# A change to a kernel

A Trainium2 kernel in raw Bass. Each change is traced through the code before it is run; then its result is given, and at the end why.

## The inputs

From the reference program:

~~~python
D_MODEL = 1024
BATCH = 1
SEQ = 512
DEPTH = 1
CHUNK = 64
MEM_LEN = 256
EPS = 1e-6
NEG = -1e30
FOX_HEAD_DIM = 64
D_FOX = 3 * D_MODEL // 4
FOX_HEADS = D_FOX // FOX_HEAD_DIM
Q_BLOCK = 128
D_S5 = 3 * D_MODEL // 4
S5_GROUP = 16
S5_GROUPS = D_S5 // S5_GROUP
S5_STATE = 64
D_MEM = D_MODEL // 2
MEM_HEADS = 4
MEM_HEAD_DIM = D_MEM // MEM_HEADS
N_BRANCH = 3
IN_SIZES = (D_FOX, D_FOX, D_FOX, FOX_HEADS, D_FOX,
            D_S5, D_S5,
            D_MEM, D_MEM,
            N_BRANCH * D_MODEL)
N_IN = sum(IN_SIZES)
DEPTH_2 = 2
HEAD_DIM = 64
A_Q_HEADS = 8
A_KV_HEADS = 2
B_GROUPS = ((128, 1), (512, 4), (2048, 16))
B_HEADS = 4
N_B = len(B_GROUPS)
D_FF = 4 * D_MODEL
GRID_W = 64
ROPE_THETA = 10000.0
A_Q_W = A_Q_HEADS * HEAD_DIM
A_KV_W = A_KV_HEADS * HEAD_DIM
B_W = B_HEADS * HEAD_DIM
IN_SIZES_2 = [A_Q_W, A_KV_W, A_KV_W] + [B_W] * (3 * N_B) + [D_MODEL, D_MODEL]
IN_W = sum(IN_SIZES_2)
IN_SPLITS = [int(v) for v in np.cumsum(IN_SIZES_2)[:-1]]
def setup_inputs(seed=0):
    out = dict(first_inputs(seed))
    for name, value in second_inputs(seed + 1).items():
        if name != "x":
            out[name + "_2"] = value
    return out
def setup_inputs(seed=0):
    import zlib
    import numpy as np
    out = dict(_drawn_inputs(seed))
    spreads = {}
    factors = {'g_norm': 8.0,
     'g_mem_norm': 8.0,
     'g_final': 2.84,
     'b_merge': 8.0,
     'lam_re': 64.0,
     'lam_im': 64.0,
     'log_step': 64.0,
     's5_b_re': 64.0,
     's5_b_im': 64.0,
     's5_c_re': 64.0,
     's5_c_im': 64.0,
     'b_glu': 8.0,
     'g_mix_2': 5.105,
     'q_norm_a_2': 8.0,
     'k_norm_a_2': 8.0,
     'q_norm_b_2': 8.0,
     'k_norm_b_2': 8.0}
    for name, (base, spread) in spreads.items():
        noise = np.random.default_rng([zlib.crc32(name.encode()), seed]).standard_normal(out[name].shape)
        drawn = base * np.exp(spread * noise) if base else spread * noise
        out[name] = __import__('jax').numpy.asarray(drawn.astype(out[name].dtype))
    for name, factor in factors.items():
        out[name] = (out[name] * factor).astype(out[name].dtype)
    return out
~~~

## The kernel

This version passes the check below. Parts that the changes do not touch are left out, as marked.

~~~python
import math
import numpy as np
import concourse.bass as bass
from concourse import mybir
F32 = mybir.dt.float32
F32R = mybir.dt.float32r
I32 = mybir.dt.int32
ALU = mybir.AluOpType
ACT = mybir.ActivationFunctionType
AX_X = mybir.AxisListType.X
P = 128
SEQ = 512
TT = SEQ // P
D = 1024
KD = D // P
EPS = 1e-6
NEG = -1e30
SLOTS = 3
# ... lines 19 to 21 left out
FOX_H, FOX_D, D_FOX = 12, 64, 768
# ... lines 23 to 26 left out
PARTS = G5 // G6
MEM, MEM_H, MEM_D = 256, 4, 128
O_Q, O_K, O_V, O_F, O_GF, O_U, O_GS, O_QM, O_GM, O_GL = (
# ... lines 30 to 44 left out
        self.sem = sem
# ... lines 46 to 48 left out
        self.K = K
# ... lines 50 to 72 left out
class Kit:
# ... lines 74 to 103 left out
    def slot(self, i):
# ... lines 105 to 139 left out
def load_weights(K, sp):
    for i, (src, _, _, _) in enumerate(K.slabs):
# ... lines 142 to 150 left out
        if len(src) == 1:
            sp.dma_start(K.slot(i), src[0]).then_inc(landed, 16)
        else:
            for s, part in enumerate(src):
                rows = slice(s * HD, (s + 1) * HD) if s < 2 else slice(0, P)
                blocks = slice(0, 4) if s < 2 else slice(4, 6)
                sp.dma_start(K.slot(i)[rows, blocks, :], part).then_inc(landed, 16)
def split_weights(K, pool):
    nc = K.nc
    hi_done, lo_done = K.sig("half_high"), K.sig("half_split")
    for j in range(len(K.half_at)):
# ... lines 162 to 166 left out
        raw = K.slot(i)[:, 2 * c:2 * c + 2, :] if i in K.deep else K.slot(i)[:, :, c * P:(c + 1) * P]
# ... lines 168 to 175 left out
def plan_slabs(K, T):
    halves = 0
    landed = [0] * SLOTS
    K.first = {}
    def add(name, w, rows, col0, cols, split=True, part=None, pairs=False, width=SLAB_W, below=None):
        nonlocal halves
        for c in range(0, cols, width):
            if part is not None and c // width != part:
                continue
            n = min(width, cols - c)
            cols_of = w[rows[0]:rows[1], col0 + c:col0 + c + n]
            if pairs:
                half = (rows[1] - rows[0]) // 2
                ap = [cols_of[s * half:(s + 1) * half].rearrange("(k d) n -> d k n", d=HD) for s in range(2)]
            else:
                ap = [cols_of.rearrange("(k p) n -> p k n", p=P)]
            deep = (rows[1] - rows[0]) // P
            if below is not None:
                ap.append(below[0][0:below[1], col0 + c:col0 + c + n].rearrange("(k p) n -> p k n", p=P))
                deep += below[1] // P
            slot = len(K.slabs) % SLOTS
            landed[slot] += len(ap)
            K.landings[len(K.slabs)] = landed[slot]
            K.first.setdefault(name, len(K.slabs))
            if split:
                K.half_of[len(K.slabs)] = halves
                K.position[(len(K.slabs), 0)], K.position[(len(K.slabs), 1)] = halves, halves + 1
                halves += 2
                if width == SEQ:
                    K.deep.add(len(K.slabs))
            K.slabs.append((ap, deep, n, split))
    K.ada_after = {}
    K.ada_order = []
    K.ada_slab = {}
# ... lines 210 to 215 left out
        last = len(K.slabs) - 1
        key = (last, 1) if K.slabs[last][3] else (last, None)
        K.ada_after[key] = len(K.slabs)
        K.ada_slab[len(K.slabs)] = (l, i)
        K.ada_order.append((l, i))
        K.done[len(K.slabs)] = (K.sig("ada_scaled").sem, l * 24 + i + 1)
        add(f"ada{l}{i}", T["w_ada_2"][l], (0, D), 0, 6 * D, False, part=i)
    w = T["w_in"][0]
    dm = (0, D)
# ... lines 225 to 233 stand in the diff
            ada(0)
    add("gf", w, dm, O_GF, 768)
    add("qm", w, dm, O_QM, 512)
    for i in range(2):
        add("mk", T["w_mem_kv"][0], dm, 0, 512, False, part=i)
        ada(0)
    for i in range(2):
        add("mv", T["w_mem_kv"][0], dm, 512, 512, False, part=i)
        if i < 1:
            ada(0)
    add("gm", w, dm, O_GM, 512)
    for mp in range(4):
        for b, (pw, rows) in enumerate((("w_proj_fox", 768), ("w_proj_s5", 768), ("w_proj_mem", 512))):
            add(f"merge{mp}{b}g", w, dm, O_GL + D * b, D, part=mp)
# ... lines 248 to 252 left out
    for i in range(4):
        add("out", T["w_out"][0], dm, 0, D, part=i)
        if i == 1:
            ada(0)
    for l in range(LAYERS):
# ... lines 258 to 261 left out
        for mp in range(4):
            add(f"m{l}{mp}ga", w2, dm, 3072, D, part=mp)
            add(f"m{l}{mp}gb", w2, dm, 4096, D, part=mp)
        for mp in range(4):
            add(f"m{l}{mp}p", T["w_branch_a_2"][l], (0, 512), 0, D, part=mp, pairs=True, below=(T["w_branch_b_2"][l], 256))
        for i in range(4):
            add(f"out{l}", T["w_out_2"][l], dm, 0, D, part=i)
            if l == 0 and i < 3:
                ada(0)
        for what, kg in FF_ORDER:
            for c in range(4):
                if what == 1:
                    add(f"ff1{l}{kg}{c}", T["w_ff1_2"][l], dm, 0, FF, part=4 * kg + c)
# ... lines 275 to 280 left out
    K.half_at = {h: key for key, h in K.position.items()}
    if n_ada != [24, 24] or K.ada_order != sorted(K.ada_order):
        raise ValueError(f"slabs of ada: {n_ada}")
def ada_scale(K, e, slab):
    l, i = K.ada_slab[slab]
    n = l * 24 + i
    w = K.slot(slab)
    K.slab_here(e, slab)
    for k in range(KD):
        ins = K.nc.scalar.activation(w[:, k, :], w[:, k, :], ACT.Copy, scale=K.c_act[:, k:k + 1])
    ins.then_inc(K.sig("ada_products").sem, 1)
def ada_add(K, e, slab):
# ... lines 293 to 297 left out
    K.nc.vector.tensor_reduce(K.ada_acc[:, n % 2, :], K.slot(slab).rearrange("p k n -> p n k"), AX_X, ALU.add
# ... lines 299 to 315 left out
def tiles_stage(K, tiles, banks, act=None, dve=None, act_on=None, after=None, entry=None, arriving=None, tensor_entry=None, act_lead=4,
                also=None, ahead=None, ada_bank=7, late=None, entry_at=None, waits=None, ada_lead=2, ada_lag=3):
    nc, ps = K.nc, K.ps
    made, taken, between = (K.sig(s) for s in ("tile_made", "tile_taken", "act_to_dve"))
    m0, t0, b0 = made.total, taken.total, between.total
    after = after or {}
# ... lines 322 to 346 left out
    with K.stage(entry, arriving[2] if arriving else tensor_entry) as block:
        @block.tensor
        def _(pe):
# ... lines 350 to 360 left out
            first = 0
            if arriving is not None:
                first = 2
# ... lines 364 to 372 left out
            for n, t in enumerate(tiles):
                if n < first:
# ... lines 375 to 434 left out
        K.close(scalar=between)
    n_ada = sum(len(x) for x in ada.values())
    K.sig("ada_taken").total += n_ada
    K.close(tensor=made, vector=taken)
    if n_ada:
        K.close(ada=K.sig("ada_taken"))
class Stream:
    def __init__(self, K, tiles, banks, take, arriving=None, also=None):
        self.K, self.tiles, self.banks, self.take_one = K, tiles, banks, take
# ... lines 444 to 455 left out
        K = self.K
# ... lines 457 to 476 left out
    def take(self, e, upto):
        while (self.took + 1) * self.size <= upto:
            n = self.took
            e.wait_ge(self.made.sem, self.m0 + n + 1)
            self.take_one(e, n, self.K.ps[:, self.banks[n], :]).then_inc(self.taken.sem, 1)
            self.took += 1
            if self.also is not None:
                self.also(e, n)
def products(bank, rows, cols, pairs, key):
    return [(bank, rows, cols, a, b, key, i == 0, i == len(pairs) - 1) for i, (a, b) in enumerate(pairs)]
def column_tiles(K, slab0, n_tiles, kt, rhs, n=SEQ, bank=0):
    out = []
    for m in range(n_tiles):
        s = slab0
        for _ in range(m // 2):
            s = K.next_slab(s)
        c = (m % 2) * P
        if K.slabs[s][3]:
            hi, lo = K.half(s, m % 2)
            rh, rl = rhs
            pairs = [p for k in range(kt) for p in ((hi[:, k, :], rh[:, k, 0:n]), (hi[:, k, :], rl[:, k, 0:n]),
                                                    (lo[:, k, :], rh[:, k, 0:n]))]
            out.append(products(bank, P, (0, n), pairs, (s, m % 2)))
        else:
            w = K.slot(s)
            out.append(products(bank, P, (0, n), [(w[:, k, c:c + P], rhs[:, k, 0:n]) for k in range(kt)], (s, None)))
    return out
# ... lines 504 to 513 left out
def add_square(K, e, x, n, sq):
    if n == 0:
        return K.nc.vector.tensor_tensor(K.sums, x, x, ALU.mult)
    ins = K.nc.vector.tensor_tensor(sq, x, x, ALU.mult)
# ... lines 518 to 520 left out
    return K.nc.vector.tensor_tensor(K.sums, K.sums, sq, ALU.add)
def norm_stage(K, src, gain, dst, shift, sums, last, twice=None, banks=(7, 6, 1)):
    nc, v, ps = K.nc, K.nc.vector, K.ps
    first, second, third = banks
# ... lines 525 to 534 left out
    tiles, outer = K.sig("tile_taken"), K.sig("outer_normed")
# ... lines 536 to 540 left out
    with K.stage(tensor_entry={}) as block:
        @block.tensor
        def _(pe):
# ... lines 544 to 581 left out
            spread_root(first, 4).then_inc(spread.sem, 1)
# ... lines 583 to 588 left out
        def _(e):
            e.wait_ge(turned.sem, t0 + 1)
            if twice is not None:
                nc.scalar.activation(nar[:, 3, :], ps[:, 2:6, 0], ACT.Sqrt, bias=K.eps_squared, scale=1.0 / D
                                     ).then_inc(root.sem, 1)
                e.wait_ge(turned.sem, t0 + 2)
                nc.scalar.activation(nar[:, 0, 2:4], ps[:, 6:8, 0], ACT.Sqrt, bias=K.eps[:, 0:1], scale=1.0 / D)
                nc.scalar.activation(nar[:, 0, 0:2], ps[:, 0:2, 0], ACT.Sqrt, bias=K.eps[:, 0:1], scale=1.0 / D
                                     ).then_inc(root.sem, 1)
            else:
                nc.scalar.activation(nar[:, 3, :], ps[:, 2:6, 0], ACT.Sqrt, bias=K.eps[:, 0:1], scale=1.0 / D
                                     ).then_inc(root.sem, 1)
            def round_up(k):
                e.wait_ge(scaled.sem, s0 + k + 1)
                nc.scalar.activation(dst[0][:, k, :], tmp[:, k % 2, :], ACT.Identity, bias=shift[:, k:k + 1]
                                     ).then_inc(high.sem, 1)
            for k in range(KD):
                round_up(k)
                if k == 1 and twice is not None:
                    e.wait_ge(spread.sem, w0 + 2)
                    nc.scalar.activation(outer_rstd[:, :], ps[:, second, :], ACT.Copy).then_inc(copied.sem, 1)
        @block.vector
        def _(e):
# ... lines 612 to 616 left out
            def low_part(k):
                e.wait_ge(high.sem, h0 + k + 1)
                v.scalar_tensor_tensor(dst[1][:, k, :], tmp[:, k % 2, :], shift[:, k:k + 1], dst[0][:, k, :].bitcast(F32),
                                       ALU.add, ALU.subtract).then_inc(low.sem, 1)
            e.wait_ge(spread.sem, w0 + 1)
            for k in range(KD):
                if k >= 2:
                    e.wait_ge(low.sem, l0 + k - 1)
                v.scalar_tensor_tensor(tmp[:, k % 2, :], src[:, k, :], gain[:, k:k + 1],
                                       ps[:, first, :], ALU.mult, ALU.mult).then_inc(scaled.sem, 1)
# ... lines 627 to 644 left out
    K.close(tensor=spread)
    before = dict(K.last)
    K.close(scalar=high, vector=low)
    if twice is not None:
        outer.total += 1
        K.close(vector=outer)
    return low, l0, before, 1
def attention_stage(K, steps, probs, turned, first_slab, stream=None, paces=None):
    nc, ps = K.nc, K.ps
# ... lines 654 to 705 left out
    with K.stage() as block:
# ... lines 707 to 769 left out
        def _(e):
            for i in range(U + LAG + 1):
                if stream is not None:
                    stream.take(e, paces[i])
# ... lines 774 to 784 left out
                if stream is not None:
                    stream.take(e, paces[i + 1] if GROUPS == 1 else (paces[i] + paces[i + 1]) // 2)
                j = i - LAG
                if 0 <= j < U:
# ... lines 789 to 791 left out
                    if GROUPS == 1:
                        e.wait_ge(T.sem, t0 + j + 1)
                        nc.scalar.activation(turned[j % T_BUFS][:, :, 0:w], t_pair(w), ACT.Copy).then_inc(C.sem, 1)
                    else:
                        flat = turned[j % T_BUFS].rearrange("p u n -> p (u n)")
                        for k in range(GROUPS):
                            g = GROUPS * j + k
                            e.wait_ge(T.sem, t0 + g + 1)
                            nc.scalar.activation(flat[:, 512 * k:512 * k + 512], ps[:, 4 + jobs[(j, k)] % 2, :], ACT.Copy
                                                 ).then_inc(C.sem, 1)
                if stream is not None and i == U + LAG:
                    stream.take(e, paces[-1])
        @block.vector
        def _(e):
            for i in range(U + LAG + 2):
# ... lines 807 to 814 left out
                if i < U:
# ... lines 816 to 823 left out
                    if st["bias"] is not None:
                        for u in range(2):
                            x = nc.vector.tensor_tensor_reduce(
                                out=s_view(i, u, w), in0=s_view(i, u, w), in1=st["bias"](u), scale=1.0, scalar=-3e38,
# ... lines 828 to 852 left out
    K.close(tensor=V, scalar=C, vector=N)
def wide_attention_stage(K, steps, probs, turned, stream, paces):
    nc, ps = K.nc, K.ps
# ... lines 856 to 863 left out
    with K.stage() as block:
# ... lines 865 to 904 left out
        def _(e):
            for i in range(U + 1):
                j = i - 1
                if j >= 0:
# ... lines 909 to 911 left out
                    for k in range(3):
                        e.wait_ge(T.sem, t0 + 3 * j + k + 1)
                        nc.scalar.activation(flat[:, 512 * k:512 * k + 512], ps[:, 4 + k % 2, :], ACT.Copy
# ... lines 915 to 922 left out
                stream.take(e, paces[i][0])
            stream.take(e, paces[U][2])
        @block.vector
        def _(e):
            for i in range(U + 1):
# ... lines 928 to 935 left out
                if i < U:
                    st = steps[i]
                    e.wait_ge(S.sem, s0 + i + 1)
                    for u in range(2):
                        x = nc.vector.tensor_tensor_reduce(
                            out=scores_of(u), in0=scores_of(u), in1=st["bias"](u), scale=1.0, scalar=-3e38,
# ... lines 942 to 954 left out
    K.close(tensor=V, scalar=C, vector=N)
# ... lines 956 to 982 left out
def s5_stages(K, T, arriving):
# ... lines 984 to 1025 left out
    staged = R("staged", [P, 4, SEQ], 89600)
    flog = K.xT[0:FOX_H, 6, :]
    qA = R("qA", [P, FOX_H // 2, SEQ], 0)
    kA = R("kA", [P, FOX_H // 2, SEQ], 12288)
    forget = R("forget", [P, 3, 2, SEQ], 24576)
    memn = R("memn", [P, 2, D], 36864)
    vS = R("vS", [P, TT, D_FOX], 49152)
# ... lines 1033 to 1038 left out
    K.fox = dict(qA=qA, kA=kA, vS=vS, forget=forget, causal=causal, memn=memn, here=here, load_forget=load_forget)
    bb1, bb2 = B1, B2
    ps = K.ps
    loaded, ready, turned, acted = (K.sig(s) for s in ("s5_loaded", "s5_ready", "s5_turned", "s5_acted"))
    spread = K.sig("log_step_spread")
    def load_parameters(sp):
        sp.wait_ge(K.sig("x_turned").sem, KD)
        sp.wait_ge(K.sig("x_squared").sem, TT)
        sp.dma_start(lamn[:, 0, 0:P5], T["lam_re"][0]).then_inc(loaded.sem, 16)
        sp.dma_start(lamn[:, 0, P5:P], T["lam_re"][0]).then_inc(loaded.sem, 16)
        sp.dma_start(lamn[:, 1, 0:P5], T["lam_im"][0]).then_inc(loaded.sem, 16)
        sp.dma_start(lamn[:, 1, P5:P], T["lam_im"][0]).then_inc(loaded.sem, 16)
        sp.dma_start(lscol[:, :], T["log_step"].rearrange("l g -> g l")).then_inc(loaded.sem, 16)
        sp.dma_start(B1[0:P5, :, :], T["s5_b_re"][0].rearrange("g p h -> p g h")).then_inc(loaded.sem, 16)
        sp.dma_start(B1[P5:P, :, :], T["s5_b_im"][0].rearrange("g p h -> p g h")).then_inc(loaded.sem, 16)
        sp.dma_start(crow[:, :, 0:P5], T["s5_c_re"][0].rearrange("(t g) h p -> (g h) t p", t=6)).then_inc(loaded.sem, 16)
# ... lines 1055 to 1073 stand in the diff
                                        ps.rearrange("p (c s) -> p s c", s=CH), ACT.Copy)
        if n < Q_N:
            if n == GS_N:
                e.wait_ge(xa.sem, 16)
            return nc.scalar.activation(K.gate[:, n - GS_N, :], ps, ACT.Copy)
# ... lines 1079 to 1088 stand in the diff
                e.wait_ge(away[x].sem, 16 * aways[x])
        rows = staged[:, slot:slot + 2, :].rearrange("p a n -> p (a n)")
        return nc.scalar.activation(rows[:, t * SLAB_W:(t + 1) * SLAB_W], ps[:, 0:SLAB_W], ACT.Copy)
    def also(e, n):
# ... lines 1093 to 1105 stand in the diff
                        staged[:, slot:slot + 2, :].rearrange("p a n -> p (a n)").rearrange("p (t n) -> p t n", t=TT)
                        ).then_inc(away[slot].sem, 16)
            aways[slot] += 1
    stream = Stream(K, tiles, [6 + n % 2 for n in range(len(tiles))], take, arriving, also)
    END = 24 * len(tiles)
# ... lines 1111 to 1118 stand in the diff
        "bk_turned", "toeplitz_made", "drive_made", "y_made"))
    (bkT_copied, pad_copied, sines, drive_swapped, scan_swapped, y_copied) = (K.sig(s) for s in (
        "bkT_copied", "toeplitz_copied", "sines_made", "drive_swapped", "scan_swapped", "y_copied"))
    laid, cosines = K.sig("toeplitz_laid"), K.sig("cosines_made")
    sm, ln, fr, qb, gelu = (K.sig(s) for s in ("forget_summed", "forget_ln", "forget_rows", "fox_loaded", "y_gelu"))
    u_back = [K.sig(f"u_back{n}") for n in range(2)]
    y_out = [K.sig(f"y_out{n}") for n in range(2)]
    y_back = [K.sig(f"y_back{n}") for n in range(2)]
    su_g = K.scratch_u.rearrange("(g h) (s c) -> h g s c", h=H5, s=CH)
    sy_g = K.scratch_y.rearrange("(g h) (s c) -> h g s c", h=H5, s=CH)
# ... lines 1129 to 1146 left out
    def next_turn(sp, n):
        sp.wait_ge(y_made.sem, n + 1)
        if n + 2 < PARTS:
            load_u(sp, n + 2)
        if n >= 1:
            load_y(sp, n - 1)
        store_y(sp, n)
    def spread_forget(sp):
        sp.wait_ge(sm.sem, 1)
        sp.dma_start(K.scratch_f, fw[:, 4, :]).then_inc(fr.sem, 16)
        sp.dma_start(causal[:, :], T["const_causal"]).then_inc(fr.sem, 16)
        sp.wait_ge(fr.sem, 32)
        for m in range(3):
# ... lines 1160 to 1166 stand in the diff
    K.sync_turns.setdefault(K.first["glu_z2"] + 1, []).append(spread_forget)
    before = dict(K.last)
    part = lambda n: slice(n * G6, (n + 1) * G6)
    shape2 = [P, G6, NC5]
    with K.stage(before, arriving[2]) as block:
        @block.tensor
        def _(pe):
            stream.feed(pe, 48)
            pe.wait_ge(loaded.sem, 16 * 9)
# ... lines 1176 to 1190 left out
            def turn_part(n):
                stream.feed(pe, turn_at[n])
# ... lines 1193 to 1198 left out
            def pad_part(n):
                stream.feed(pe, pad_at[n])
# ... lines 1201 to 1209 left out
            for n in range(PARTS):
# ... lines 1211 to 1218 left out
                if n + 1 < PARTS:
                    turn_part(n + 1)
                    pad_part(n + 1)
                stream.feed(pe, out_at[n])
# ... lines 1223 to 1229 left out
                    ins = nc.tensor.matmul(out, W[n % 2][:, g, 1:CH + 1, :], H[:, g, :], start=False, stop=True)
                ins.then_inc(y_made.sem, 1)
            stream.feed(pe, END)
        @block.scalar
        def _(e):
            e.dma_start(K.scratch_x.rearrange("(t p) n -> p t n", p=P), K.xT[:, :, :]).then_inc(xa.sem, 16)
            stream.take(e, 144)
            e.wait_ge(ready.sem, 3)
            nc.scalar.activation(tB[:, :, :], tE[:, :, :], ACT.Sin, scale=-TURN).then_inc(acted.sem, 1)
# ... lines 1239 to 1244 stand in the diff
                nc.scalar.activation(BkT[:, :, :], ps[:, 2:4, :].rearrange("p b n -> p (b n)").rearrange(
                    "p (g n) -> p g n", g=G6), ACT.Copy).then_inc(bkT_copied.sem, 1)
                stream.take(e, turn_at[n])
            def make_sines(n):
                e.wait_ge(angles.sem, n + 1)
                nc.scalar.activation(sinj[n % 2], cosj[n % 2][:, :, :], ACT.Sin, scale=TURN).then_inc(sines.sem, 1)
                nc.scalar.activation(half[:, :, :], cosj[n % 2][:, :, :], ACT.Sin, scale=0.5 * TURN
                                     ).then_inc(sines.sem, 1)
                e.wait_ge(sines.sem, 2 * n + 2)
                K.link(e, "act_step", nc.scalar.activation(half[:, :, :], half[:, :, :], ACT.Square, scale=2.0 ** 0.5))
                nc.scalar.activation(cosj[n % 2][:, :, :], half[:, :, :], ACT.Copy, bias=1.0, scale=-1.0
                                     ).then_inc(cosines.sem, 1)
            def lay_toeplitz(n):
                e.wait_ge(pad_made.sem, n + 1)
                if n >= 1:
                    e.wait_ge(laid.sem, 16 * CH * n)
                nc.scalar.activation(pad[:, :, 112:240], ps[0:H5, 0:2, :].rearrange("p b n -> p (b n)").rearrange(
                    "p (g n) -> p g n", g=G6), ACT.Copy).then_inc(pad_copied.sem, 1)
                stream.take(e, pad_at[n])
                e.wait_ge(pad_copied.sem, n + 1)
                if n >= 1:
# ... lines 1266 to 1273 stand in the diff
            copy_turned(0)
            make_sines(0)
            for n in range(PARTS):
                e.wait_ge(drive_made.sem, n + 1)
                if n >= 1:
                    e.wait_ge(state_made.sem, n)
                swapped(ps[:, 4, :].rearrange("p (g c) -> p g c", g=G6), drive_swapped)
                lay_toeplitz(n)
                if n + 1 < PARTS:
                    copy_turned(n + 1)
                    make_sines(n + 1)
                e.wait_ge(scan_made.sem, n + 1)
                swapped(Gs[:, :, :], scan_swapped)
                stream.take(e, pad_at[n + 1] if n + 1 < PARTS else out_at[n] - 24)
                e.wait_ge(y_made.sem, n + 1)
                if n >= 1:
                    e.wait_ge(y_out[(n - 1) % 2].sem, 16 * CH * ((n - 1) // 2 + 1))
                nc.scalar.activation(Y[:, :, :], ps[:, 5, :].rearrange("p (g c) -> p g c", g=G6), ACT.Copy
                                     ).then_inc(y_copied.sem, 1)
                stream.take(e, out_at[n])
# ... lines 1294 to 1303 stand in the diff
            step = lambda i: K.link(e, "act_step", i)
            step(nc.scalar.activation(fw[:, 2, :], flog, ACT.Abs))
            step(nc.scalar.activation(fw[:, 2, :], fw[:, 2, :], ACT.Exp, scale=-1.0))
            nc.scalar.activation(fw[:, 2, :], fw[:, 2, :], ACT.Ln, bias=K.one[0:FOX_H, 0:1]).then_inc(ln.sem, 1)
            stream.take(e, END - rest // 2)
            gelu_of(0)
            gelu_of(1)
            stream.take(e, END - rest // 4)
            gelu_of(2)
            gelu_of(3)
            stream.take(e, END)
            gelu_of(4)
# ... lines 1316 to 1322 stand in the diff
            e.wait_ge(loaded.sem, 16 * 9)
            v.tensor_scalar(lamn[:, 2, :], K.ones[0:G5, :], lscol[:, 0:1], None, ALU.mult).then_inc(spread.sem, 1)
            e.wait_ge(turned.sem, 1)
            step(v.tensor_copy(lam[:, :, :], K.ps[:, 0, 0:3 * G5].rearrange("p (i g) -> p i g", i=3)))
            e.wait_ge(turned.sem, 2)
            flat = C1[:, :, :].rearrange("p g h -> p (g h)")
            cps = K.ps[:, 1:3, :].rearrange("p b n -> p (b n)")
            v.tensor_copy(flat[0:P5], cps[0:P5, 0:G5 * H5])
            v.tensor_scalar(flat[P5:P], cps[P5:P, 0:G5 * H5], -1.0, None, ALU.mult).then_inc(ready.sem, 1)
            e.wait_ge(turned.sem, 3)
# ... lines 1333 to 1423 left out
            for n in range(PARTS):
                co, si = cosj[n % 2][:, :, :], sinj[n % 2]
                drive = ps[:, 4, :].rearrange("p (g c) -> p g c", g=G6)
                if n + 1 < PARTS:
                    drive_table(n + 1)
                if n + 1 < PARTS:
                    angle_table(n + 1)
                e.wait_ge(angles.sem, min(n + 2, PARTS))
# ... lines 1432 to 1438 left out
                if n + 1 < PARTS:
# ... lines 1440 to 1452 left out
            add_skip(PARTS - 2)
            e.wait_ge(y_made.sem, PARTS)
# ... lines 1455 to 1460 left out
            add_skip(PARTS - 1)
# ... lines 1462 to 1466 left out
    for g in (bk_made, w_made, angles, scan_made, state_made, d_done, bk_turned, pad_made, drive_made, y_made, bkT_copied,
              pad_copied, drive_swapped, scan_swapped, y_copied):
        g.total += PARTS
    sines.total += 2 * PARTS
    laid.total += 16 * CH * PARTS
    us.total += 16
    xa.total += 16
    for n in range(4):
        away[n].total += 16 * aways[n]
# ... lines 1476 to 1478 left out
    qb.total += 48
    K.sig("mem_loaded").total += 16
    gelu.total += 6
    K.close(vector=d_done, tensor=stream.made, scalar=gelu)
    arriving = (gelu, 0, {}, 1)
    tiles = []
    for i in range(3):
        tiles += column_tiles(K, K.first[f"glu_z{i}"], 2, 6, yP)
    th = [R("glu_tmp", [P, SEQ], 83968)[:, :], K.xT[:, 7, :]]
    gated = K.y_s5
    def glu_act(e, n, ps):
        nc.scalar.activation(gated[:, n, :], K.gate[:, n, :], ACT.Tanh, scale=0.5)
        return nc.scalar.activation(th[n % 2], ps[:, 0, :], ACT.Tanh, bias=K.half_b_glu[:, n:n + 1], scale=0.5)
# ... lines 1492 to 1498 left out
    tiles_stage(K, tiles, 1, act=glu_act, dve=glu_dve, arriving=arriving, act_lead=2, late=late, ada_lead=0)
# ... lines 1500 to 1502 left out
def load_stage(K, T):
    nc, R, ps = K.nc, K.region, K.ps
# ... lines 1505 to 1510 left out
    nar, dst = K.narrow, K.hT
# ... lines 1512 to 1522 left out
    K.g_norm, K.g_mem_norm, K.g_final = col("g_norm", 8), col("g_mem_norm", 8), col("g_final", 8)
    K.s5_d = col("s5_d", 6)
    K.g_mix = [col("g_mix_2", 8, 8 * l) for l in range(LAYERS)]
    K.g_mlp = [col("g_mlp_2", 8, 8 * l) for l in range(LAYERS)]
    K.c_col = col("c_2", 8)
    K.b_ada = [K.cols[:, 1, 48 * l:48 * l + 48] for l in range(LAYERS)]
# ... lines 1529 to 1532 left out
    with K.stage() as block:
# ... lines 1534 to 1564 left out
        def _(e):
# ... lines 1566 to 1574 left out
            nc.scalar.activation(nar[:, 3, :], nar[:, 0, :], ACT.Sqrt, bias=K.eps[:, 0:1], scale=1.0 / D
                                 ).then_inc(root.sem, 1)
            for n in range(4, KD):
                if n == 6:
                    e.wait_ge(rows_turned.sem, 1)
                    nc.scalar.activation(K.cols[:, 0, 0:n_rows], ps[:, 0, 0:n_rows], ACT.Copy)
                    nc.scalar.activation(K.cols[:, 1, 0:96], ps[:, 0, P:P + 96], ACT.Copy).then_inc(cols.sem, 1)
                e.wait_ge(turned.sem, n + 1)
                nc.scalar.activation(K.xT[:, n, :], ps[:, n, :], ACT.Copy).then_inc(by_act.sem, 1)
            for k in range(KD):
                e.wait_ge(scaled.sem, k + 1)
                nc.scalar.activation(dst[0][:, k, :], tmp[:, k % 2, :], ACT.Copy).then_inc(high.sem, 1)
        @block.vector
        def _(e):
# ... lines 1589 to 1604 left out
            def low_part(k):
                e.wait_ge(high.sem, k + 1)
                v.tensor_tensor(dst[1][:, k, :], tmp[:, k % 2, :], dst[0][:, k, :].bitcast(F32), ALU.subtract
# ... lines 1608 to 1628 left out
    K.close(loads=ld, tensor=spread, xdve=by_dve, xact=by_act, cols=cols)
    arriving = (low, 0, dict(K.last), 1)
    K.close(scalar=high, vector=low)
# ... lines 1632 to 1642 left out
    K.close(vector=ha, scalar=si)
    return arriving
def fox_stages(K, T, late):
    nc, R, ps = K.nc, K.region, K.ps
    v = nc.vector
    qA, kA, vS, forget, causal, memn, here = (K.fox[x] for x in ("qA", "kA", "vS", "forget", "causal", "memn", "here"))
    causal_half = R("causal_half", [P, P], 73728, mybir.dt.bfloat16)
    ident_half = R("ident_half", [P, P], 73984, mybir.dt.bfloat16)
    K.ident_half = ident_half[:, :]
    K.qm = [K.xT[:, 6, :], K.xT[:, 7, :]] + [R(f"qm{i}", [P, SEQ], 36864 + 2048 * i)[:, :] for i in range(2)]
    K.memT = R("memT", [P, KD, MEM], 40960)
    squares = R("mem_squares", [P, D], 45056)
    nar = K.narrow
    def take(e, n, x):
        if n < 6:
            return nc.scalar.activation(K.xT[:, n, :], x, ACT.Copy)
        return nc.scalar.activation(K.qm[n - 6], x, ACT.Copy, scale=MEM_D ** -0.5)
    tiles = column_tiles(K, K.first["gf"], 6, KD, K.hT) + column_tiles(K, K.first["qm"], 4, KD, K.hT)
    stream = Stream(K, tiles, [(6, 5, 7)[n % 3] for n in range(10)], take)
# ... lines 1662 to 1665 left out
    before = {name: x for name, x in K.last.items() if name != "ada"}
    with K.stage(before, {}) as block:
# ... lines 1668 to 1685 left out
        def _(e):
# ... lines 1687 to 1694 left out
            nc.scalar.activation(nar[:, 8, 0:2], nar[:, 7, 0:2], ACT.Sqrt, bias=K.eps[:, 0:1], scale=1.0 / D
                                 ).then_inc(root.sem, 1)
            stream.take(e, 24)
            e.wait_ge(inverted.sem, 1)
            for t in range(2):
                nc.scalar.activation(memn[:, t, :], memn[:, t, :], ACT.Copy, scale=nar[:, 9, t:t + 1]
                                     ).then_inc(scaled.sem, 1)
            stream.take(e, 72)
# ... lines 1703 to 1721 left out
    K.close(tensor=turned, scalar=scaled, vector=copied, store=stored, loads=K.sig("fox_loaded"))
# ... lines 1723 to 1725 left out
    for m in range(FOX_H // 2):
        for i in range(TT):
            w = (i + 1) * P
            def scores(u, c, n, m=m, i=i):
                rows = slice(u * FOX_D, (u + 1) * FOX_D)
                return qA[rows, m, i * P:(i + 1) * P], kA[rows, m, c:c + n]
# ... lines 1732 to 1738 left out
            def values(u, b, m=m):
                return vS[:, b, (2 * m + u) * FOX_D:(2 * m + u + 1) * FOX_D]
            steps.append(dict(width=w, chunks=[(c, min(256, w - c)) for c in range(0, w, 256)], scores=scores,
                              bias=bias, diagonal=causal_half[:, :], values=values,
                              place=lambda o, u: o[u * FOX_D:(u + 1) * FOX_D, 0:P], whole=lambda o: o[:, 0:P],
                              apart=True, ready=ready, behind=behind,
                              out=K.y_fox[:, m, i * P:(i + 1) * P]))
    attention_stage(K, steps, [probs[:, k] for k in range(3)], [turned[:, k] for k in range(2)], K.first["gf"], stream,
# ... lines 1747 to 1749 left out
    K.close(stream=stream.taken)
# ... lines 1751 to 1754 left out
def mem_stages(K, T):
# ... lines 1756 to 1766 left out
    tiles = column_tiles(K, K.first["mk"], 4, KD, memT, n=MEM)
    for i in range(2):
        s = K.first["mv"] + 2 * i
        w = K.slot(s)
# ... lines 1771 to 1775 left out
    def also(e, n):
        if n < 6:
            nc.scalar.activation(th[:, n, :], K.xT[:, n, :], ACT.Tanh, scale=0.5).then_inc(tanh.sem, 1)
# ... lines 1779 to 1787 left out
    tiles_stage(K, tiles, 1, dve=dve, also=also, ada_bank=6, late=last, ada_lag=5)
# ... lines 1789 to 1792 left out
    stream = Stream(K, column_tiles(K, K.first["gm"], 4, KD, K.hT), [(7, 6, 5)[n % 3] for n in range(4)],
                    lambda e, n, x: nc.scalar.activation(gm[:, n, :], x, ACT.Copy))
# ... lines 1795 to 1817 left out
    attention_stage(K, steps, [probs[:, k] for k in range(3)], [turned[:, k] for k in range(2)], K.first["gm"], stream,
                    [24 + 6 * i for i in range(9)] + [84, 96, 96])
    K.close(stream=stream.taken)
    before = dict(K.last)
    th = R("mem_tanh", [P, 4, SEQ], 32768)
    tanh, gated = K.sig("mem_tanh_made"), K.sig("mem_gated")
    with K.stage() as block:
        @block.scalar
        def _(e):
            for n in range(4):
                nc.scalar.activation(th[:, n, :], gm[:, n, :], ACT.Tanh, scale=0.5).then_inc(tanh.sem, 1)
# ... lines 1829 to 1835 left out
    K.close(vector=gated, scalar=tanh)
# ... lines 1837 to 1859 left out
    K.turn_before(K.position[(K.first["merge00g"], 0)], split_fox_and_s5)
    K.turn_before(K.position[(K.first["merge01g"], 0)], split_mem)
    branches = [(highs[a:b], lows[a:b], split.sem, b) for a, b in ((0, 6), (6, 12), (12, 16))]
    return before, branches
def merge_tiles(K, branches, n_pairs, names):
    tiles = []
    for mp in range(n_pairs):
        for b, (highs, lows, _, _) in enumerate(branches):
            g, p = names(mp, b)
            ga = column_tiles(K, g, 2, KD, K.hT)
# ... lines 1870 to 1875 left out
def merge_stage(K, branches, names, bias, merged, tmp, parts, tensor_entry):
# ... lines 1877 to 1882 left out
    def act(e, n, ps):
# ... lines 1884 to 1886 left out
        return nc.scalar.activation(tmp[:, n % 4, 0, :], ps[:, 0, :], ACT.Tanh, bias=bias[:, KD * b + m:KD * b + m + 1],
                                    scale=0.5)
# ... lines 1889 to 1902 left out
    tiles_stage(K, merge_tiles(K, branches, 4, names), 2, act=act, dve=dve, tensor_entry={}, entry_at=(2, tensor_entry),
                waits=waits)
# ... lines 1905 to 1911 left out
def block_one(K, T, arriving):
    nc, R = K.nc, K.region
    v = nc.vector
    K.y_s5 = R("y_s5", [P, 6, SEQ], 87552)
    K.y_fox = R("y_fox", [P, 6, SEQ], 75264)
    K.y_mem = R("y_mem", [P, 4, SEQ], 67072)
    late = s5_stages(K, T, arriving)
    fox_stages(K, T, late)
    before, branches = mem_stages(K, T)
# ... lines 1921 to 1924 left out
    merge_stage(K, branches,
                lambda mp, b: (K.first[f"merge{mp}{b}g"], K.first[f"merge{mp}{b}p"]), K.half_b_merge, merged, tmp, split, before)
    K.close(x_back=K.sig("x_back"))
# ... lines 1928 to 1944 left out
    def out_squares(e, n):
# ... lines 1946 to 1951 left out
        nc.scalar.activation(square[:, n % 2, 1, :], xq[:, n, :], ACT.Square, scale=K.g_both[:, n:n + 1]
# ... lines 1953 to 1957 left out
    tiles_stage(K, column_tiles(K, K.first["out"], KD, KD, split), 1, dve=out_dve, also=out_squares, ahead=first_gains,
# ... lines 1959 to 1961 left out
    K.outer = (xq, (squared, summed), sums, [[square[:, n % 2, x, :] for n in (KD - 2, KD - 1)] for x in range(2)])
QK = {0: 0, 1: 0, 2: 1, 3: 2, 4: 3, 6: 4, 7: 5, 9: 6, 10: 7}
def qkv_stage(K, l, rope, gn, arriving):
# ... lines 1965 to 1976 left out
    before = dict(K.last)
    def rotation(e, i):
# ... lines 1979 to 1983 left out
        for lo in range(0, HD, 2 * half):
            for x, y in ((lo, lo + half), (lo + half, lo)):
                gs = gn[:, i, y:y + half].unsqueeze(1).broadcast_to([P, TT, half])
                ins = v.scalar_tensor_tensor(TS[:, i, :, x:x + half], rope[:, a + 1, :, x:x + half], sc, gs,
# ... lines 1988 to 1990 left out
    first = K.first[f"qkv{l}"]
# ... lines 1992 to 1999 left out
    for x in range(24):
        K.weight_used((first + x // 2, x % 2), MA.sem, b["qkv_made"] + x + 1)
    with K.stage(before, arriving[2]) as block:
        @block.tensor
        def _(pe):
            for g in range(6):
# ... lines 2006 to 2010 left out
                for x in range(4):
                    slab, c = first + 2 * g + x // 2, x % 2
                    K.weight_here(pe, (slab, c))
                    hi, lo = K.half(slab, c)
                    for y in range(2):
# ... lines 2016 to 2018 left out
                        for t in range(TT):
                            out = K.ps[:, 4 - g % 2 * 4 + t, :]
                            xh, xl = (h[:, k, t * P:(t + 1) * P] for h in K.hT)
# ... lines 2022 to 2029 left out
        def _(e):
            for i in range(12):
# ... lines 2032 to 2035 left out
                if i in QK:
# ... lines 2037 to 2041 left out
                    nc.scalar.activation(small[:, q % 2, 1, 0:4 * heads(i)], small[:, q % 2, 0, 0:4 * heads(i)],
                                         ACT.Sqrt, bias=K.eps[:, 0:1], scale=1.0 / HD).then_inc(RO.sem, 1)
                if i not in QK:
                    nc.scalar.activation(bv[:, (i - 5) // 3], psv(i, n), ACT.Copy).then_inc(VT.sem, 1)
                elif i == 2:
                    nc.scalar.activation(av[:, :, :], psv(i, SLAB_W)[:, :, P:2 * P], ACT.Copy).then_inc(VT.sem, 1)
# ... lines 2048 to 2092 left out
    K.tok, K.pairs, K.av, K.bv = tok, pairs, av, bv
    K.close(tensor=MA, scalar=VT, vector=DO)
def turn_stage(K, turn, stream, paces):
    nc, ps = K.nc, K.ps
# ... lines 2097 to 2102 left out
    with K.stage(entry, tensor_entry={}) as block:
# ... lines 2104 to 2122 left out
        def _(e):
            e.wait_ge(K.sig("x_spilled").sem, K.sig("x_spilled").total)
            stream.take(e, paces[0])
            for n in range(len(turn)):
                if n < ACTED:
                    e.wait_ge(made.sem, m0 + n + 1)
                    nc.scalar.activation(turn[n][1], ps[:, n % BUFS, :], ACT.Copy).then_inc(acted.sem, 1)
                stream.take(e, paces[n + 1])
# ... lines 2131 to 2139 left out
    K.close(tensor=made, scalar=acted, vector=taken)
# ... lines 2141 to 2143 left out
    K.rope = rope, gn
# ... lines 2145 to 2163 left out
def layer(K, T, l):
# ... lines 2165 to 2170 left out
    K.close(gains=ga)
    if l == 0:
        xq, squared, sums, last = K.outer
        arriving = norm_stage(K, xq, gains[:, 3, :], K.hT, ada[:, 0:8], sums[1], last[1],
                              (squared, K.g_final, K.xT, sums[0], last[0]), banks=(2, 3, None))
    else:
        arriving = norm_stage(K, K.xT, gains[:, 0, :], K.hT, ada[:, 0:8], K.sums, K.square_last, banks=(0, 1, 6))
# ... lines 2178 to 2192 left out
    gate_slab = K.first[f"m{l}0ga"]
    tiles = []
    for mp in range(4):
        for b in "ab":
            tiles += column_tiles(K, K.first[f"m{l}{mp}g{b}"], 2, KD, K.hT)
    stream = Stream(K, tiles, [(6, 5, 7)[(n + 1) % 3] if n < 10 else 7 - n % 2 for n in range(16)],
                    lambda e, n, ps: nc.scalar.activation(gates[n], ps, ACT.Tanh, scale=0.5))
# ... lines 2200 to 2235 left out
    K.close(loads=ml)
# ... lines 2237 to 2255 left out
    K.turn_before(K.half_of[K.first[f"m{l}0p"]], split_ya)
    def high_part(k):
        nc.scalar.activation(highs[k], rows_of[k], ACT.Copy).then_inc(yh.sem, 1)
# ... lines 2259 to 2293 left out
    K.close(stream=stream.taken)
# ... lines 2295 to 2311 left out
    def mix_high(e, m):
        e.wait_ge(xs_made.sem, gated + m + 1)
        nc.scalar.activation(split[0][:, m, :], mixed[:, m % 2, 0, :], ACT.Copy).then_inc(xh.sem, 1)
        if m == 3:
            e.dma_start(K.xT[:, :, :], sx).then_inc(xb.sem, 16)
    tiles = []
    for m in range(KD):
        slab = K.first[f"m{l}{m // 2}p"]
# ... lines 2320 to 2322 left out
    before = dict(K.last)
    tiles_stage(K, tiles, 2, dve=mix_dve, also=mix_high, waits={(0, 0): (al.sem, al0 + 4), (0, 12): (yl.sem, yl0 + 2)})
# ... lines 2325 to 2331 left out
    K.close(x_back=xb, vector=xl, scalar=xh)
    def residual(m, ps, gate):
        return v.scalar_tensor_tensor(K.xT[:, m, :], ps[:, 0, :], gate[:, m:m + 1], K.xT[:, m, :], ALU.mult, ALU.add)
    K.sums = R(f"squares_summed{l}", [P, SEQ], 97664)[:, :]
    square = R(f"squared{l}", [P, 2, SEQ], 84992)
    K.square_last = square[:, 0, :]
# ... lines 2338 to 2346 left out
    tiles_stage(K, column_tiles(K, K.first[f"out{l}"], KD, KD, split), 1, dve=out_dve, ahead=mlp_gain,
                arriving=(xl, xl0, before, 5))
    ga.total += 1
    K.close(gains=ga)
    arriving = norm_stage(K, K.xT, gains[:, 1, :], K.hT, ada[:, 24:32], K.sums, K.square_last)
# ... lines 2352 to 2355 left out
    tiles, place, after, ended, made = [], [], {}, {}, 0
    for what, q in FF_ORDER:
        if what == 2:
            after[len(tiles)] = ended[q]
        for c in range(4):
            x = K.hT if what == 1 else [h[:, q % 2] for h in hid]
            tiles += column_tiles(K, K.first[f"ff{what}{l}{q}{c}"], 2, KD, x)
# ... lines 2363 to 2368 left out
    def ff_dve(e, n, ps):
# ... lines 2370 to 2376 left out
        sq, r = square[:, j % 2, :], rel[:, j % 4, :]
        hi, lo = (h[:, q % 2, m, :] for h in hid)
        K.link(e, "dve_step", v.tensor_tensor(sq, r, r, ALU.mult))
        K.link(e, "dve_step", v.tensor_copy(hi, sq))
        return v.tensor_tensor(lo, sq, hi.bitcast(F32), ALU.subtract)
# ... lines 2382 to 2384 left out
    tiles_stage(K, tiles, 1, act=ff_act, dve=ff_dve, act_on=lambda n: place[n][0] == 1, after=after, ahead=next_gains,
                arriving=arriving)
def turn_back_stage(K):
    v = K.nc.vector
    K.xo = K.region("xo", [P, TT, D], 0)
    tiles = []
# ... lines 2391 to 2394 left out
    tiles_stage(K, tiles, 1, dve=lambda e, n, ps: v.tensor_copy(K.xo[:, n // 2, (n % 2) * 512:(n % 2 + 1) * 512],
                                                                ps[:, 0, :]))
# ... lines 2397 to 2404 left out
def build(nc, T, out):
    K = Kit(nc)
    K.const = nc.alloc_sbuf_tensor("const", [P, 3 * P + 64], F32)
    K.ident, K.ones, K.swap = (K.const[:, i * P:(i + 1) * P] for i in range(3))
    K.counts = K.const[:, 3 * P:3 * P + 64]
    K.cols = nc.alloc_sbuf_tensor("cols", [P, 2, P], F32)
    K.eps = nc.alloc_sbuf_tensor("eps", [P, 1], F32)
    K.one = K.ones[:, 0:1]
    K.b_forget = nc.alloc_sbuf_tensor("b_forget_col", [FOX_H, 1], F32)
    K.half_b_glu = nc.alloc_sbuf_tensor("half_b_glu", [P, 6], F32)
    K.half_b_merge = nc.alloc_sbuf_tensor("half_b_merge", [P, 24], F32)
    K.c_act = nc.alloc_sbuf_tensor("c_act", [P, KD], F32)
    K.ada = nc.alloc_sbuf_tensor("ada", [P, LAYERS, 48], F32)
    K.ada_acc = nc.alloc_sbuf_tensor("ada_acc", [P, 2, SLAB_W], F32)
    K.gains = nc.alloc_sbuf_tensor("gains", [P, 4, KD], F32)
    K.narrow = nc.alloc_sbuf_tensor("narrow", [P, 14, TT], F32)
    K.g_both = K.narrow[:, 10:12, :].rearrange("p a b -> p (a b)")
    K.eps_squared = K.narrow[:, 12, 0:1]
    K.rowsum = nc.alloc_sbuf_tensor("rowsum", [P, 4, 2], F32)
    K.rowrec = nc.alloc_sbuf_tensor("rowrec", [P, 4, 2], F32)
    K.small = nc.alloc_sbuf_tensor("small", [P, 2, 4, 16], F32)
    K.negmax = nc.alloc_sbuf_tensor("negmax", [P, 4, 2], F32)
    K.rowmax = nc.alloc_sbuf_tensor("rowmax", [P, 4, 2], F32)
    x_at = nc.sbuf_base
    K.xT = nc.alloc_sbuf_tensor("xT", [P, KD, SEQ], F32)
# ... lines 2430 to 2432 left out
    K.x_high = nc.alloc_sbuf_tensor_at("x_high", [P, KD, SEQ], F32R, offset=x_at)
    K.hT = tuple(nc.alloc_sbuf_tensor(f"hT_{x}", [P, KD, SEQ], F32R) for x in ("high", "low"))
    K.ring = nc.alloc_sbuf_tensor("ring", [P, SLOTS, SLAB], F32)
    K.ring_hi, K.ring_lo = (nc.alloc_sbuf_tensor(f"ring_{x}", [P, 2, KD, SLAB_W], F32R) for x in ("high", "low"))
# ... lines 2437 to 2511 left out
~~~

## The check

Each version is built for the chip and then run in the instruction-level simulator with its race detector on. The run must end, and the outputs must be finite and agree with the reference within bounds. A version can fail by a data race, a semaphore race, a deadlock, NaN or inf, wrong values, a read of memory that it has not written, or a refusal by the build. The simulator fills memory that was never written with NaN and refuses most reads of bytes that still belong to an earlier tile.

## Change 1, to the kernel above

~~~diff
--- before.py
+++ after.py
@@ -225,9 +225,9 @@
     add("u", w, dm, O_U, 768)
     add("gs", w, dm, O_GS, 768)
     add("q", w, dm, O_Q, 768)
-    add("k", w, dm, O_K, 768)
     add("f", w, dm, O_F, SLAB_W)
     add("v", w, dm, O_V, 768)
+    add("k", w, dm, O_K, 768)
     for i in range(3):
         add(f"glu_z{i}", T["w_glu"][0], (0, 768), 0, 768, False, part=i)
         if i != 1:
@@ -1055,19 +1055,22 @@
         sp.dma_start(crow[:, :, P5:P], T["s5_c_im"][0].rearrange("(t g) h p -> (g h) t p", t=6)).then_inc(loaded.sem, 16)
     K.sync_turns[K.first["u"] + SLOTS] = [load_parameters]
     tiles = []
-    for name in ("u", "gs", "q", "k"):
+    for name in ("u", "gs", "q"):
         tiles += column_tiles(K, K.first[name], 6, KD, K.hT)
     tiles += [[m[:5] + ((K.first["f"], 2),) + m[6:] for m in t] for t in column_tiles(K, K.first["f"], 1, KD, K.hT)]
     for i in range(3):
         tiles += token_tiles(K, K.first["v"] + i, K.hT)
-    U_N, GS_N, Q_N, K_N, F_N, V_N = 0, 6, 12, 18, 24, 25
+    tiles += column_tiles(K, K.first["k"], 6, KD, K.hT)
+    U_N, GS_N, Q_N, F_N, V_N, K_N = 0, 6, 12, 18, 19, 31
     us, xa = K.sig("u_stored"), K.sig("x_away")
     away = [K.sig(f"qkv_away{n}") for n in range(4)]
     aways = [0] * 4
     su = K.scratch_u
     sq, sk, sv = K.scratch_q, K.scratch_k, K.scratch_v.rearrange("(t p) n -> p t n", p=P)
     def slot_of(n):
-        return (n - Q_N) % 4 if n < F_N else 2 * ((n - V_N) // TT % 2)
+        if V_N <= n < K_N:
+            return 2 * ((n - V_N) // TT % 2)
+        return (n - (Q_N if n < F_N else K_N)) % 4
     def take(e, n, ps):
         if n < GS_N:
             return nc.scalar.activation(uP[:, n, :].rearrange("p (s c) -> p s c", s=CH),
@@ -1079,10 +1082,11 @@
         if n == F_N:
             return nc.scalar.activation(flog, ps[0:FOX_H, :], ACT.Identity, bias=K.b_forget[:, 0:1])
         slot = slot_of(n)
-        if n < F_N:
-            if aways[slot]:
-                e.wait_ge(away[slot].sem, 16 * aways[slot])
-            return nc.scalar.activation(staged[:, slot, :], ps, ACT.Copy, scale=FOX_D ** -0.5 if n < K_N else 1.0)
+        if n < F_N or n >= K_N:
+            for x in (slot,) if n < F_N else (slot - slot % 2, slot):
+                if aways[x]:
+                    e.wait_ge(away[x].sem, 16 * aways[x])
+            return nc.scalar.activation(staged[:, slot, :], ps, ACT.Copy, scale=FOX_D ** -0.5 if n < F_N else 1.0)
         t = (n - V_N) % TT
         if t == 0:
             for x in (slot, slot + 1):
@@ -1093,13 +1097,13 @@
         if n == GS_N - 1:
             e.wait_ge(stream.taken.sem, stream.t0 + n + 1)
             e.dma_start(su.rearrange("(t p) n -> p t n", p=P), uP[:, :, :]).then_inc(us.sem, 16)
-        if Q_N <= n < F_N:
+        if Q_N <= n < F_N or n >= K_N:
             slot = slot_of(n)
-            dst, m = (sq, n - Q_N) if n < K_N else (sk, n - K_N)
+            dst, m = (sq, n - Q_N) if n < F_N else (sk, n - K_N)
             e.wait_ge(stream.taken.sem, stream.t0 + n + 1)
             e.dma_start(dst[m * P:(m + 1) * P, :], staged[:, slot, :]).then_inc(away[slot].sem, 16)
             aways[slot] += 1
-        if n >= V_N and (n - V_N) % TT == TT - 1:
+        if V_N <= n < K_N and (n - V_N) % TT == TT - 1:
             slot, i = slot_of(n), (n - V_N) // TT
             e.wait_ge(stream.taken.sem, stream.t0 + n + 1)
             e.dma_start(sv[:, :, i * SLAB_W:(i + 1) * SLAB_W],
@@ -1111,8 +1115,8 @@
     START, W_MADE = 264, 300
     turn_at = [(START if n == 0 else W_MADE + 66 * (n - 1) + 24) for n in range(PARTS)]
     pad_at = [(W_MADE if n == 0 else W_MADE + 66 * (n - 1) + 54) for n in range(PARTS)]
-    out_at = [W_MADE + 66 * (n + 1) for n in range(4)] + [660, 720]
-    turn_at[5], pad_at[5] = 588, 630
+    out_at = [366, 432, 535, 660, 767, 799]
+    turn_at[3:], pad_at[3:] = [456, 581, 706], [513, 638, 752]
     (bk_made, w_made, angles, scan_made, state_made, d_done) = (K.sig(s) for s in (
         "bk_made", "w_made", "angles_made", "scan_made", "state_made", "skip_added"))
     (bk_turned, pad_made, drive_made, y_made) = (K.sig(s) for s in (
@@ -1160,7 +1164,7 @@
             load_forget(sp, m)
     slab0 = K.first["u"]
     K.sync_turns[slab0 + 6] = [first_turn]
-    slab_at = lambda x: slab0 + (x // 48 if x < 600 else 13 + (x - 600) // 96)
+    slab_at = lambda x: slab0 + (x // 48 if x < 456 else 10 + (x - 456) // 96 if x < 744 else 13 + (x - 744) // 48)
     for n in range(PARTS):
         K.sync_turns.setdefault(min(slab_at(out_at[n]) + 3, K.first["glu_z0"]), []).append(lambda sp, n=n: next_turn(sp, n))
     K.sync_turns.setdefault(K.first["glu_z0"], []).append(lambda sp: load_y(sp, PARTS - 1))
@@ -1239,6 +1243,8 @@
             nc.scalar.activation(tC[:, :, :], tE[:, :, :], ACT.Sin, scale=0.5 * TURN).then_inc(acted.sem, 1)
             stream.take(e, START - 24)
             def copy_turned(n):
+                if n >= 1:
+                    stream.take(e, turn_at[n] - 24)
                 e.wait_ge(bk_turned.sem, n + 1)
                 if n >= 1:
                     e.wait_ge(drive_made.sem, n)
@@ -1266,8 +1272,6 @@
                     e.wait_ge(y_made.sem, n)
                 for r in range(CH):
                     e.dma_start(TT5[r * H5:(r + 1) * H5, :, :], pad[:, :, r * H5:r * H5 + P]).then_inc(laid.sem, 16)
-                    if n == PARTS - 1 and r % 3 == 2:
-                        stream.take(e, out_at[n - 1] + 24 * (r // 3 + 1))
             def swapped(src, signal):
                 nc.scalar.activation(X[0:P5], src[P5:P], ACT.Copy)
                 nc.scalar.activation(X[P5:P], src[0:P5], ACT.Copy, scale=-1.0).then_inc(signal.sem, 1)
@@ -1294,10 +1298,10 @@
             def gelu_of(t):
                 e.wait_ge(d_done.sem, t + 1)
                 nc.scalar.activation(yP[:, t, :], yP[:, t, :], ACT.Gelu_apprx_tanh).then_inc(gelu.sem, 1)
-            for x in away:
-                e.wait_ge(x.sem, 16 * 3)
+            for x, n in zip(away, (4, 2, 2, 1)):
+                e.wait_ge(x.sem, 16 * n)
             e.dma_start(qA[:, :, :], sq.rearrange("(t p) n -> p t n", p=P)).then_inc(qb.sem, 16)
-            e.dma_start(kA[:, :, :], sk.rearrange("(t p) n -> p t n", p=P)).then_inc(qb.sem, 16)
+            e.dma_start(vS[:, :, :], sv).then_inc(qb.sem, 16)
             e.dma_start(memn[:, :, :], T["mem"][0].rearrange("(t p) d -> p t d", p=P)).then_inc(K.sig("mem_loaded").sem, 16)
             rest = END - out_at[-1]
             stream.take(e, END - rest * 3 // 4)
@@ -1316,7 +1320,7 @@
             gelu_of(5)
             for x in away:
                 e.wait_ge(x.sem, 16 * aways[away.index(x)])
-            e.dma_start(vS[:, :, :], sv).then_inc(qb.sem, 16)
+            e.dma_start(kA[:, :, :], sk.rearrange("(t p) n -> p t n", p=P)).then_inc(qb.sem, 16)
         @block.vector
         def _(e):
             step = lambda ins: K.link(e, "dve_step", ins)
~~~

### Trace

1. The diff, in order.
 - `plan_slabs`: slab order becomes u, gs, q, f, v, k. With three slabs each (one for f), the offsets from `slab0` are u 0-2, gs 3-5, q 6-8, f 9, v 10-12, k 13-15, `glu_z0` 16.
 - `tiles`: the k column tiles go last, with new index bounds.
 - `slot_of`, `take` and `also`: the `staged` slots and the `away` waits are regrouped.
 - `out_at`, `turn_at`, `pad_at` and `slab_at`: a new pacing of products against slabs.
 - `copy_turned`: an added `stream.take`. `lay_toeplitz`: an interleaved `take` is removed.
 - The loads of `vS` and `kA` change places; the `away` counts before the first loads change.

2. Are the indices right? u 0-5, gs 6-11, q 12-17, f 18, v 19-30 (3 slabs of 4), k 31-36 give 37 tiles, so `END = 24 * 37 = 888`. `U_N, GS_N, Q_N, F_N, V_N, K_N = 0, 6, 12, 18, 19, 31` matches. In `slab_at`, f covers 432-456, and 432 // 48 = 9. v starts at 456 with 96 per slab, up to 744. k starts at 744 with 48 per slab. These agree with step 1. The scale test `n < F_N` picks tiles 12-17, which are the q tiles, and k gets 1.0. f goes to `flog` before the slot code is reached.

3. Can a `staged` slot be overwritten while its store still reads it?
 - q uses slots 0,1,2,3,0,1, leaving `aways` = (2,2,1,1).
 - v slab 0 waits on slots 0 and 1 and stores under `away[0]` (3). Slab 1 waits on slots 2 and 3 and stores under `away[2]` (2). Slab 2 waits `away[0]` at 48 and `away[1]` at 32, then stores under `away[0]` (4). Counts: (4,2,2,1).
 - Tile 31, slot 0, waits `away[0]` at 64, which covers v slab 2. Tile 32, slot 1, waits pair (0,1): `away[0]` at 80, `away[1]` at 32.
 - Tile 33, slot 2, waits 32, covering v slab 1. Tile 34, slot 3, waits `away[2]` at 48 and `away[3]` at 16.
 - Tile 35 waits 80; tile 36 waits 96 and 48.
 The pair wait `(slot - slot % 2, slot)` closes the odd slots, whose v store is counted on the even semaphore.

4. Do the counts `(4, 2, 2, 1)` before the qA and vS loads prove every q and v store landed? When that line is reached, `take(e, 799)` has consumed floor(799/24) = 33 tiles, so k tiles 31 and 32 have issued stores on `away[0]` and `away[1]`. The Trainium skill's DMA page warns that a later DMA's partial increments can fill an earlier one's count on a shared semaphore. Here tile 31 already waited `away[0]` at 64, and tile 32 waited 80 and 32, before those later stores were issued. `away[2]` and `away[3]` have no later store issued yet. The counts are exact.

5. Does the late kA load see all of k? Final `aways` are (6,4,3,2), and the loop waits `16 * aways[...]` on each before the load. All six k stores are covered. It also ends the reads of `staged` (89600-97792) before `y_s5` at 87552 is written in the glu stage.

6. Can PE and ACT block each other? Banks alternate `6 + n % 2`, so feeding to x needs ceil(x/24) - 2 tiles taken; `take(x)` takes floor(x/24). PE order: 264, 300, then (324, 354, 366), (390, 420, 432), (456, 513, 535), (581, 638, 660), (706, 752, 767), 799, 888, which is monotone.
 - Trip 0: ACT holds 12 after `pad_at[0]`; feed 324 needs 12. Then `take(354)` gives 14, and feed 366 needs 14.
 - Trip 2: ACT holds 18. Feed 456 needs 17. `take(456)` gives 19, `take(513)` gives 21; feed 513 needs 20 and feed 535 needs 21. ACT waits on `y_made` only after holding 21.
 - Trip 3: ACT holds 22. Feed 581 needs 23; the added `take(581 - 24 = 557)` gives 23 before the `bk_turned` wait. Without that take, this trip would block. Then 24 and 26 against needs of 25 (638) and 26 (660).
 - Trip 4: holds 27; the added take at 682 gives 28, and feed 706 needs 28. `take(752)` gives 31; feeds 752 and 767 need 30.
 - Trip 5: holds 31. Feed 799 needs 32; `take(e, out_at[n] - 24)` at 775 gives 32 before the `y_made` wait.
 The removed take in `lay_toeplitz` is therefore not needed.

7. Can the sync queue block? Turns sit at `slab_at(out_at[n]) + 3`: 10, 12, 13, 15, 16, and 17 clipped to 16. Turn n waits for `y_made` n+1, which PE reaches in slabs 7, 9, 10, 12, 13, 14, all loaded before the turn. ACT's wait on `y_out` in trip 5 needs turn 4 at slab 16; slab 15 reuses the slot of slab 12, finished at 744, below 799. `load_u(n + 2)` in turn n precedes the drive of part n+2: turn 3 needs only `y_made` 4 at 660, while part 5 starts after 767. No cycle appears.

8. After the loop `rest` is 89: takes go to 822, 844, 866, 888 (34, 35, 36, 37 tiles). PE can feed two tiles past ACT, and `gelu_of` waits only on vector work that sync feeds. The end drains.

9. Does the earlier write of `flog` (tile 18 rather than 24) hit live data? It is `K.xT[0:FOX_H, 6, :]`, and the copy of xT away was awaited at `n == GS_N` with `e.wait_ge(xa.sem, 16)`. No printed line writes that row otherwise within the stage.

10. Is the `vS` region free at its earlier load? `vS` covers 49152-61440. It used to be loaded after `gelu_of(5)`, hence after all of `d_done`; now it is issued after `y_made` 6 but before the last `add_skip`. qA (0-12288) does not overlap it, nor does memn (36864-45056). `yP` cannot lie there, since the glu products read it after `vS` has been loaded in the passing code. The place of the other operands of `add_skip` is in left-out lines, so an overlap can be neither shown nor excluded.

11. Does a consumer rely on the load order? `qb.total += 48` still matches three loads of 16, and `loads=K.sig("fox_loaded")` closes on it. The `here` wait is left out; the full count of `fox_loaded` covers all three DMAs, in whatever order they land.

12. Weighing: indices, slots, counts and pacing all close, including tight trips 3 to 5. The riskiest new access is the early `vS` load, whose data is closed by `zip(away, (4, 2, 2, 1))`; its destination rests on the unseen region layout. The forecast is a pass, with a data race on `vS` as the alternative.

Verdict before the run: it passes the check (chance of passing: 70 in 100).

### Result

The version passed the check.

## Why change 1 passed

A near version deadlocked:

~~~text
DeadlockException: Deadlock detected!
simulate(): machine quiescent with 20 timeline(s) still parked — deadlock:
  Core 0: PE waits for ACT, ACT waits for PE.
  Core 0: PE is stuck at I-1124 (Matmult, kernel.py:473): stream_taken (Sem138) is 22 and must b
~~~

From that version to this one:

~~~diff
--- before.py
+++ after.py
@@ -1244,4 +1244,6 @@
             stream.take(e, START - 24)
             def copy_turned(n):
+                if n >= 1:
+                    stream.take(e, turn_at[n] - 24)
                 e.wait_ge(bk_turned.sem, n + 1)
                 if n >= 1:
~~~

The tightest place is the handshake between `stream.feed` on PE and `stream.take` on ACT after the new pacing. Tiles use banks `6 + n % 2`, so PE may start a tile only when the tile two before it has been taken. With `out_at = [366, 432, 535, 660, 767, 799]` and `turn_at[3:]` = 456, 581, 706, the jump from `out_at[2]` to `turn_at[4]` is 46 products.

In trip n = 3, ACT enters having taken 535 // 24 = 22 tiles. PE's `turn_part(4)` feeds to 581, into tile 24, which needs 23 taken. PE signals `bk_turned` only after that feed, and `copy_turned(4)` waits for it. The added `stream.take(e, turn_at[n] - 24)` takes to 557, giving 23 before that wait. The tile taken needs no further grant from ACT.

The near version lacks exactly these two lines. Its message says PE waits for ACT, ACT for PE, with `stream_taken` at 22. The required value is cut off, but the arithmetic gives 23. It names no ACT instruction; the `bk_turned` wait is the likely one. Trip 4 would have been short too: 27 held, 28 needed for 706 (not run).

The deciding rule, that a two-bank stream must not wait for work queued behind a feed it has not granted, comes from the code and the message.

On a chip. No chip run of this version is shown, and a pass in the simulator leaves that open.

The trace in hindsight. The forecast was right. Step 6 decided it: 22 held, feed 581 needs 23, `take(581 - 24 = 557)` gives 23, and "Without that take, this trip would block" is what the near run shows, down to the value 22. The formula for feed in step 6 assumed the left-out body of `Stream`; the message supports it. Steps 3 to 5 recount correctly: (4, 2, 2, 1) before the first loads, (6, 4, 3, 2) at the end. Step 10 left open whether `vS` at 49152 meets bytes still used by the last `add_skip`, and step 11 the left-out `here` wait; the simulator found no race at either, which settles them for the check only.

To carry over. When a stream of tiles shared by two engines is paced anew, compare at each cross-engine wait the tiles the consumer has taken with the tiles the producer needs before it can signal. Here two banks allow a lead of only two tiles.
